# A change to a kernel

A Trainium2 kernel in Tile for eight cores. Each change is traced through the code before it is run; then its result is given, and at the end why.

## The inputs

From the reference program:

~~~python
D_MODEL = 2048
BATCH = 1
SEQ = 512
DEPTH = 1
N_META = 16
BLOCK_Q = 128
SB_HEADS = 8
SB_HEAD_DIM = 128
SB_WIDTH = SB_HEADS * SB_HEAD_DIM
DIFF_HEADS = 8
DIFF_QK_DIM = 64
DIFF_V_DIM = 2 * DIFF_QK_DIM
DIFF_QK_WIDTH = DIFF_HEADS * 2 * DIFF_QK_DIM
DIFF_WIDTH = DIFF_HEADS * DIFF_V_DIM
MIX_WIDTH = SB_WIDTH + DIFF_WIDTH
IN_SIZES = (SB_WIDTH, SB_WIDTH, SB_WIDTH, SB_WIDTH,
            DIFF_QK_WIDTH, DIFF_QK_WIDTH, DIFF_WIDTH, DIFF_WIDTH)
IN_WIDTH = 4 * SB_WIDTH + 2 * DIFF_QK_WIDTH + 2 * DIFF_WIDTH
ROPE_THETA = 500000.0
ROT_DIM = DIFF_QK_DIM // 4
RMS_EPS = 1e-6
SUBLN_EPS = 1e-5
kernel_name = "hybrid_stickbreak_diffattn_layer"
_drawn_inputs = setup_float32
def setup_float32(seed: int = 0) -> dict:
    key = jax.random.key(0)
    ks = jax.random.split(key, 13)
    f32 = jnp.float32
    x = jax.random.normal(ks[0], (BATCH, SEQ, D_MODEL), f32)
    meta = jax.random.normal(ks[1], (N_META, D_MODEL), f32)
    norm_w = 1.0 + 0.02 * jax.random.normal(ks[2], (DEPTH, D_MODEL), f32)
    w_in = jax.random.normal(ks[3], (DEPTH, D_MODEL, IN_WIDTH), f32) * D_MODEL ** -0.5
    q_norm_w = 1.0 + 0.02 * jax.random.normal(ks[4], (DEPTH, DIFF_QK_DIM), f32)
    k_norm_w = 1.0 + 0.02 * jax.random.normal(ks[5], (DEPTH, DIFF_QK_DIM), f32)
    lambda_q1 = 0.1 * jax.random.normal(ks[6], (DEPTH, DIFF_QK_DIM), f32)
    lambda_k1 = 0.1 * jax.random.normal(ks[7], (DEPTH, DIFF_QK_DIM), f32)
    lambda_q2 = 0.1 * jax.random.normal(ks[8], (DEPTH, DIFF_QK_DIM), f32)
    lambda_k2 = 0.1 * jax.random.normal(ks[9], (DEPTH, DIFF_QK_DIM), f32)
    subln_w = 1.0 + 0.02 * jax.random.normal(ks[10], (DEPTH, DIFF_V_DIM), f32)
    w_out = jax.random.normal(ks[11], (DEPTH, MIX_WIDTH, D_MODEL), f32) * MIX_WIDTH ** -0.5
    return {"x": x, "meta": meta, "norm_w": norm_w, "w_in": w_in,
            "q_norm_w": q_norm_w, "k_norm_w": k_norm_w,
            "lambda_q1": lambda_q1, "lambda_k1": lambda_k1,
            "lambda_q2": lambda_q2, "lambda_k2": lambda_k2,
            "subln_w": subln_w, "w_out": w_out}
def setup_float32(seed=0):
    import zlib
    import numpy as np
    out = dict(_drawn_inputs(seed))
    spreads = {}
    factors = {'norm_w': 3.761,
     'q_norm_w': 8.0,
     'k_norm_w': 8.0,
     'lambda_q1': 6.971,
     'lambda_k2': 8.0,
     'subln_w': 22.897}
    for name, (base, spread) in spreads.items():
        noise = np.random.default_rng([zlib.crc32(name.encode()), seed]).standard_normal(out[name].shape)
        drawn = base * np.exp(spread * noise) if base else spread * noise
        out[name] = __import__('jax').numpy.asarray(drawn.astype(out[name].dtype))
    for name, factor in factors.items():
        out[name] = (out[name] * factor).astype(out[name].dtype)
    return out
def setup_inputs():
    return {k: jnp.asarray(v).astype(jnp.bfloat16) for k, v in setup_float32(0).items()}
~~~

## The kernel

This version passes the check below.

~~~python
import math
import ml_dtypes
import numpy as np
from concourse import mybir
import concourse.bass as bass
AF = mybir.ActivationFunctionType
ALU = mybir.AluOpType
AX = mybir.AxisListType
BF = mybir.dt.bfloat16
FH = mybir.dt.float16
F32 = mybir.dt.float32
def input_shard_spec():
    return {"w_out": (None, None, ("core_a", "core_b", "hbm"))}
def _consts():
    pos = np.arange(528, dtype=np.float64)
    inv = 500000.0 ** (-np.arange(0, 16, 2, dtype=np.float64) / 16)
    ang = pos[:, None] * inv[None, :]
    c, s = np.cos(ang), np.sin(ang)
    row = np.concatenate([c, c, -s, s], axis=1)
    tab = np.zeros((128, 5, 32), np.float32)
    for b in range(4):
        tab[:, b] = row[16 + 128 * b:16 + 128 * (b + 1)]
    tab[112:, 4] = row[:16]
    ident = np.eye(128, dtype=np.float32)
    q = np.arange(128)[:, None]
    k = np.arange(128)[None, :]
    m_sb = np.where(k < q, 0.0, -1e30).astype(np.float32)
    m_df = np.where(k <= q, 0.0, -1e30).astype(np.float32)
    sel = np.zeros((128, 128), np.float32)
    for p in range(128):
        sel[p, 112 + p // 8] = 1.0
    cst = np.concatenate([ident, m_sb, m_df, sel], axis=1)
    return tab.reshape(128, 160), cst.astype(ml_dtypes.bfloat16)
def kernel(tc, ins, outs):
    nc = tc.nc
    x, meta, w, wo, out = ins["x"], ins["meta"], ins["w_in"], ins["w_out"], outs[0]
    tab_np, cst_np = _consts()
    tab_d = nc.inline_tensor(tab_np)
    cst_d = nc.inline_tensor(cst_np)
    lam_init = 0.8 - 0.6 * math.exp(0.0)
    SEGS = [(0, 1), (4, 5), (2, 6), (3, 7)]
    with tc.sbuf_pool(name="sbuf", bufs=1) as pool, tc.sbuf_pool(name="work", bufs=2) as wk, \
            tc.psum_pool(name="pst", bufs=2) as pst, tc.psum_pool(name="psa", bufs=3) as psa, \
            tc.psum_pool(name="pss", bufs=1) as pss, tc.psum_pool(name="psm", bufs=1) as psm:
        pid = nc.sync.partition_id()
        xs = pool.tile([128, 4, 2048], BF, name="xs")
        wt = pool.tile([128, 16, 8, 128], BF, name="wt")
        mt = pool.tile([16, 2048], BF, name="mt")
        mt8 = pool.tile([128, 256], BF, name="mt8")
        cst = pool.tile([128, 512], BF, name="cst")
        ident, m_sb, m_df, sel = (cst[:, i * 128:(i + 1) * 128] for i in range(4))
        idh = pool.tile([128, 128], FH, name="idh")
        tab = pool.tile([128, 5, 2, 16], F32, name="tab")
        nwr = pool.tile([16, 128], BF, name="nwr")
        wq = pool.tile([128, 64], BF, name="wq")
        wkn = pool.tile([128, 64], BF, name="wkn")
        lv = pool.tile([128, 4, 64], BF, name="lv")
        sub = pool.tile([128, 1], BF, name="sub")
        subc = pool.tile([128, 1], F32, name="subc")
        Ss = [pool.tile([128, 17 + 128 * (b + 1)], F32, name=f"S{b}") for b in range(4)]
        wot = pool.tile([128, 16, 256], BF, name="wot")
        xres = pool.tile([128, 4, 256], BF, name="xres")
        xv = x[0].rearrange("(b p) d -> p b d", p=128)
        wv = w[0].rearrange("(k p) (s c) -> p k s c", p=128, s=8)
        nc.scalar.dma_start(out=cst[:, 0:128], in_=cst_d[:, 0:128])
        nc.scalar.dma_start(out=nwr[:], in_=ins["norm_w"][0].rearrange("(k p) -> k p", p=128))
        nc.scalar.dma_start(out=mt[:], in_=meta[:, :])
        def load_w(p, k0, k1):
            for g in SEGS[p]:
                nc.sync.dma_start(out=wt[:, k0:k1, g, :], in_=wv[:, k0:k1, g, bass.ds(pid * 128, 128)])
        def load_x(dc):
            nc.sync.dma_start(out=xs[:, :, dc * 256:(dc + 1) * 256], in_=xv[:, :, dc * 256:(dc + 1) * 256])
        load_x(0)
        load_w(0, 0, 2)
        load_x(1)
        load_w(0, 2, 4)
        load_x(2)
        load_x(3)
        load_w(0, 4, 8)
        load_x(4)
        load_x(5)
        load_w(0, 8, 12)
        load_x(6)
        load_x(7)
        load_w(0, 12, 16)
        nc.sync.dma_start(out=cst[:, 128:512], in_=cst_d[:, 128:512])
        nc.sync.dma_start(out=tab[:].rearrange("p a b c -> p (a b c)"), in_=tab_d[:, :])
        load_w(1, 0, 8)
        load_w(1, 8, 16)
        for p in (2, 3):
            for k0 in range(0, 16, 8):
                load_w(p, k0, k0 + 8)
        nc.sync.dma_start(out=xres[:], in_=xv[:, :, bass.ds(pid * 256, 256)])
        nc.sync.dma_start(out=wot[:], in_=wo[0].rearrange("(t p) c -> p t c", p=128))
        mhalf = pool.tile([128, 8], F32, name="mhalf")
        one = pool.tile([128, 1], F32, name="one")
        half = pool.tile([128, 1], F32, name="half")
        nwT = pool.tile([128, 16], F32, name="nwT")
        xTm = pool.tile([128, 16, 16], FH, name="xTm")
        mraw = pool.tile([128, 4, 128], FH, name="mraw")
        aws = [pool.tile([128, 240 + 128 * b + 16], BF, name=f"aw{b}") for b in range(4)]
        wws = [pool.tile([128, 240 + 128 * b + 16], BF, name=f"ww{b}") for b in range(4)]
        xT = pool.tile([128, 16, 512], FH, name="xT")
        ssq = pool.tile([128, 4, 3], F32, name="ssq")
        qk = pool.tile([128, 5, 5, 128], FH, name="qk")
        qkT = pool.tile([128, 5, 5, 128], FH, name="qkT")
        vv = pool.tile([128, 5, 2, 128], BF, name="vv")
        gss = pool.tile([128, 5, 4], F32, name="gss")
        rst = pool.tile([128, 5, 4], F32, name="rst")
        rr = pool.tile([128, 8], F32, name="rr")
        ms = pool.tile([128, 8], F32, name="ms")
        mss = pool.tile([128, 1], F32, name="mss")
        mssb = pool.tile([128, 1], BF, name="mssb")
        msl = pool.tile([128, 1], BF, name="msl")
        sst = pool.tile([128, 4], F32, name="sst")
        epsr = pool.tile([128, 8], F32, name="epsr")
        hr = pool.tile([128, 4], F32, name="hr")
        ls = pool.tile([128, 2], F32, name="ls")
        le = pool.tile([128, 2], F32, name="le")
        nlam = pool.tile([128, 1], F32, name="nlam")
        mps = psm.tile([128, 2, 16], F32, name="mps")
        acc1 = [psa.tile([128, 2, 256], F32, name="acc") for _ in range(2)]
        def wseg(k, p):
            a, b = SEGS[p]
            return wt[:, k, a:b + 1:(b - a), :]
        def transx(k):
            tp = pst.tile([128, 512], BF, name="tp")
            for b in range(4):
                nc.tensor.transpose(tp[:, b * 128:(b + 1) * 128], xs[:, b, k * 128:(k + 1) * 128], ident)
            nc.vector.tensor_scalar_mul(xT[:, k, :], tp[:], nwT[:, k:k + 1])
        def squares(b, i, on_act):
            sl = (slice(0, 1024), slice(1024, 1536), slice(1536, 2048))[i]
            j = wk.tile([128, 1024], BF, name="junka" if on_act else "junkd")
            j = j[:, 0:sl.stop - sl.start]
            if on_act:
                nc.scalar.activation(j, xs[:, b, sl], AF.Square, accum_out=ssq[:, b, i:i + 1])
            else:
                nc.vector.scalar_tensor_tensor(j, xs[:, b, sl], 1.0, xs[:, b, sl], ALU.mult, ALU.mult,
                                               accum_out=ssq[:, b, i:i + 1])
        ET = mybir.EngineType
        with tc.manual_schedule(engines={ET.PE, ET.Activation, ET.DVE, ET.Pool}):
            nc.scalar.preload_act_table_set("exp_and_others")
            for t_, v_ in ((mhalf, -0.5), (one, 1.0), (half, 0.5), (ms, 1.0), (gss, 1.0)):
                nc.vector.memset(t_[:], v_)
            nc.gpsimd.memset(mraw[:], 0.0)
            nc.gpsimd.dma_start(out=mt8[:], in_=meta.rearrange("t (c d) -> (t c) d", c=8))
            for tl in aws + wws:
                nc.gpsimd.memset(tl[:, 0:112], 0.0)
            for b in range(4):
                nc.gpsimd.memset(Ss[b][:, 16 + 128 * (b + 1):17 + 128 * (b + 1)], 1.0)
            nc.gpsimd.memset(qk[:, 0:4, 2, 64:128], 0.0)
            nc.gpsimd.memset(qk[:, 0:4, 4, 0:64], 0.0)
            nc.gpsimd.dma_start(out=wq[:], in_=ins["q_norm_w"][0].partition_broadcast(128))
            nc.gpsimd.dma_start(out=wkn[:], in_=ins["k_norm_w"][0].partition_broadcast(128))
            for i, n in enumerate(["lambda_q1", "lambda_k1", "lambda_q2", "lambda_k2"]):
                nc.gpsimd.dma_start(out=lv[:, i, :], in_=ins[n][0].partition_broadcast(128))
            nc.gpsimd.dma_start(out=sub[:], in_=ins["subln_w"].rearrange("o p -> p o"))
            tpn = pst.tile([128, 512], BF, name="tp")
            nc.tensor.transpose(tpn[:, 0:16], nwr[:], ident[:16, :16])
            nc.vector.tensor_copy(nwT[:], tpn[:, 0:16])
            nc.vector.tensor_copy(idh[:], ident)
            transx(0)
            tpm = pst.tile([128, 16, 16], BF, name="tp")
            for k in range(16):
                nc.tensor.transpose(tpm[:, k, :], mt[:, k * 128:(k + 1) * 128], ident[:16, :16])
            nc.vector.tensor_mul(xTm[:], tpm[:], nwT[:].unsqueeze(2).broadcast_to([128, 16, 16]))
            transx(1)
            for k in range(16):
                for b in range(4):
                    nc.tensor.matmul(acc1[b // 2][:, b % 2, :], xT[:, k, b * 128:(b + 1) * 128], wseg(k, 0),
                                     start=(k == 0 and b % 2 == 0), stop=(k == 15), skip_group_check=True)
                nc.tensor.matmul(mps[:, 0, :], wt[:, k, 1, :], xTm[:, k, :], start=(k == 0), stop=(k == 15),
                                 skip_group_check=True)
                if k < 14:
                    transx(k + 2)
                if k == 4:
                    j2 = wk.tile([128, 256], BF, name="j2")
                    nc.scalar.activation(j2[:], mt8[:], AF.Square, scale=1.0 / 16, accum_out=mss[:])
                if 5 <= k <= 8:
                    squares(k - 5, 0, True)
                if k == 10:
                    for b in range(4):
                        squares(b, 1, True)
                if k == 13:
                    for b in range(4):
                        squares(b, 2, True)
                if k == 9:
                    nc.vector.tensor_copy(mssb[:], mss[:])
                    nc.vector.tensor_sub(msl[:], mss[:], mssb[:])
                if k == 15:
                    mtp = pst.tile([128, 1], F32, name="tp")
                    nc.tensor.matmul(mtp[:], sel, mssb[:], start=True, stop=False)
                    nc.tensor.matmul(mtp[:], sel, msl[:], start=False, stop=True)
                    nc.vector.tensor_scalar(ms[:, 4:5], mtp[:], 256.0 / 2048, 1e-6, ALU.mult, ALU.add)
            nc.vector.tensor_reduce(sst[:], ssq[:], AX.X, ALU.add)
            nc.vector.tensor_scalar(ms[:, 0:4], sst[:], 1.0 / 2048, 1e-6, ALU.mult, ALU.add)
            nc.gpsimd.tensor_tensor(rr[:, 0:5], ms[:, 0:5], mhalf[:, 0:5], ALU.pow)
            nc.vector.tensor_scalar_mul(epsr[:], ms[:], 1e-6)
            nc.vector.tensor_scalar_mul(wq[:], wq[:], 0.125)
            nc.vector.tensor_scalar_mul(subc[:], sub[:], 1.0 - lam_init)
            lj = wk.tile([128, 2, 64], F32, name="lj")
            for i in range(2):
                nc.vector.scalar_tensor_tensor(lj[:, i, :], lv[:, 2 * i, :], 1.0, lv[:, 2 * i + 1, :], ALU.mult,
                                               ALU.mult, accum_out=ls[:, i:i + 1])
            nc.scalar.activation(le[:], ls[:], AF.Exp)
            nc.vector.tensor_sub(nlam[:], le[:, 1:2], le[:, 0:1])
            nc.vector.tensor_scalar_add(nlam[:], nlam[:], -lam_init)
            nc.vector.tensor_scalar_mul(hr[:], rr[:, 0:4], 0.5)
            for b in range(4):
                src = acc1[b // 2][:, b % 2, :].rearrange("p (s c) -> p s c", s=2)
                if b < 2:
                    nc.scalar.activation(qk[:, b, 0:2, :], src, AF.Copy, scale=rr[:, b:b + 1])
                else:
                    nc.vector.tensor_scalar_mul(qk[:, b, 0:2, :], src, rr[:, b:b + 1])
        acc = {}
        def proj(key, p, b, k0, k1):
            if k0 == 0:
                acc[key] = psa.tile([128, 256], F32, name="acc")
            for k in range(k0, k1):
                nc.tensor.matmul(acc[key][:], xT[:, k, b * 128:(b + 1) * 128], wseg(k, p),
                                 start=(k == 0), stop=(k == 15))
        def rope(v, b, a, n):
            t1 = wk.tile([128, a, n, 16], F32, name="t1")
            t2 = wk.tile([128, a, n, 16], F32, name="t2")
            cb = tab[:, b, 0:1, :].unsqueeze(1).broadcast_to([128, a, n, 16])
            sbt = tab[:, b, 1:2, :].unsqueeze(1).broadcast_to([128, a, n, 16])
            nc.vector.tensor_mul(t1[:], v, cb)
            nc.vector.tensor_mul(t2[:, :, :, 0:8], v[:, :, :, 8:16], sbt[:, :, :, 0:8])
            nc.vector.tensor_mul(t2[:, :, :, 8:16], v[:, :, :, 0:8], sbt[:, :, :, 8:16])
            nc.vector.tensor_add(v, t1[:], t2[:])
        def diff_norm(b, src, gs):
            for g in gs:
                j = wk.tile([128, 64], F32, name="jg")
                nc.scalar.activation(j[:], src(g), AF.Square, accum_out=gss[:, b, g:g + 1])
            nc.vector.tensor_scalar(gss[:, b, :], gss[:, b, :], 1.0 / 64, epsr[:, b:b + 1], ALU.mult, ALU.add)
            nc.gpsimd.tensor_tensor(rst[:, b, gs[0]:4], gss[:, b, gs[0]:4], mhalf[:, gs[0]:4], ALU.pow)
            qkb = qk[:, b, :, :].rearrange("p s (c d) -> p (s c) d", c=2)
            SL = [4, 9, 6, 7]
            for g in gs:
                nc.vector.scalar_tensor_tensor(qkb[:, SL[g], :], src(g), rst[:, b, g:g + 1], wq[:] if g < 2 else wkn[:],
                                               ALU.mult, ALU.mult)
            if len(gs) == 4:
                rope(qkb[:, 4:10, 0:16].rearrange("p (a x) d -> p a x d", x=3)[:, :, 0:3:2, :], b, 2, 2)
            else:
                rope(qkb[:, 6:8, 0:16].unsqueeze(1), b, 1, 2)
        def M2(b, h):
            proj(("d", b), 1, b, h * 8, h * 8 + 8)
            if h == 0:
                return
            a = acc[("d", b)]
            diff_norm(b, lambda g: a[:, g * 64:(g + 1) * 64], [0, 1, 2, 3])
        def TQ(b):
            tp = pst.tile([128, 5, 128], FH, name="tp")
            for s in range(5):
                nc.tensor.transpose(tp[:, s, :], qk[:, b, s, :], idh[:])
            nc.scalar.copy(qkT[:, b, :, :], tp[:])
        def KMa():
            for k in range(16):
                nc.tensor.matmul(mps[:, 1, :], wt[:, k, 5, :], xTm[:, k, :], start=(k == 0), stop=(k == 15),
                                 skip_group_check=True)
            nc.vector.tensor_copy(mraw[:, 0:2, 112:128], mps[:])
        def KMb():
            mnp = pst.tile([128, 2, 128], FH, name="tp")
            for s in range(2):
                nc.tensor.transpose(mnp[:, s, :], mraw[:, s, :], idh[:])
            nc.scalar.activation(qk[:, 4, 1, :], mnp[:, 0, :], AF.Copy, scale=rr[:, 4:5])
            diff_norm(4, lambda g: mnp[:, 1, (g - 2) * 64:(g - 1) * 64], [2, 3])
        def KMc():
            tp = pst.tile([128, 2, 128], FH, name="tp")
            for i, s in enumerate((1, 3)):
                nc.tensor.transpose(tp[:, i, :], qk[:, 4, s, :], idh[:])
            nc.vector.tensor_copy(qkT[:, 4, 1:4:2, 112:128], tp[:, :, 112:128])
        def VMa():
            mps2 = psm.tile([128, 2, 16], F32, name="mps")
            for s in (0, 1):
                for k in range(16):
                    nc.tensor.matmul(mps2[:, s, :], wt[:, k, SEGS[2][s], :], xTm[:, k, :], start=(k == 0),
                                     stop=(k == 15), skip_group_check=True)
            nc.vector.tensor_copy(mraw[:, 2:4, 112:128], mps2[:])
        def VMb():
            mnp = pst.tile([128, 2, 128], FH, name="tp")
            for s in range(2):
                nc.tensor.transpose(mnp[:, s, :], mraw[:, 2 + s, :], idh[:])
            nc.scalar.activation(vv[:, 0, :, :], mnp[:], AF.Copy, scale=rr[:, 4:5])
        def M3(b, h):
            proj(("v", b), 2, b, h * 8, h * 8 + 8)
            if h == 1:
                nc.scalar.activation(vv[:, b + 1, :, :], acc[("v", b)][:].rearrange("p (s c) -> p s c", s=2), AF.Copy,
                                     scale=rr[:, b:b + 1])
        scn = [0]
        e5s, es, ss = {}, {}, {}
        def scores(b, qs, ks, mask):
            n = 128 * (b + 1)
            if b == 3:
                sc = pss.tile([128, 1024], F32, name=f"scw{scn[0]}", offset=0)
                o = 496
            else:
                sc = pss.tile([128, 512], F32, name=f"sc{scn[0]}", offset=2048 * (scn[0] % 2))
                o = 0
            scn[0] += 1
            lq = qkT[:, b, qs, :]
            nc.tensor.matmul(sc[:, o:o + 16], lq, qkT[:, 4, ks, 112:128], start=True, stop=(b == 3),
                             skip_group_check=True)
            nc.tensor.matmul(sc[:, o + 16:o + 16 + n], lq, qkT[:, 0:b + 1, ks, :], start=(b == 3), stop=False,
                             skip_group_check=True)
            nc.tensor.matmul(sc[:, o + n - 112:o + 16 + n], ident, mask, start=False, stop=True, skip_group_check=True)
            return sc[:, o:o + 16 + n]
        def SS(b):
            L = 16 + 128 * (b + 1)
            sc = scores(b, 0, 1, m_sb)
            t = wk.tile([128, 528], F32, name="t")
            nc.scalar.activation(t[:, 0:L], sc, AF.Tanh, scale=-0.5 / math.sqrt(128.0))
            kp = wk.tile([128, 528], F32, name="kp")
            nc.scalar.activation(kp[:, 0:L], t[:, 0:L], AF.Identity, scale=0.5, bias=half[:])
            S = Ss[b]
            nc.vector.tensor_tensor_scan(out=S[:, 0:L][:, ::-1], data0=kp[:, 0:L][:, ::-1],
                                         data1=one[:].broadcast_to([128, L]), initial=1.0,
                                         op0=ALU.mult, op1=ALU.mult)
            eng = nc.vector if b == 3 else nc.gpsimd
            eng.tensor_tensor(aws[b][:, 112:112 + L], S[:, 1:L + 1], S[:, 0:L], ALU.subtract)
        def SD(b, c):
            L = 16 + 128 * (b + 1)
            sc = scores(b, 2 + 2 * c, 3, m_df)
            mx = wk.tile([128, 1], F32, name="mx")
            nc.vector.tensor_reduce(mx[:], sc, AX.X, ALU.max, negate=True)
            e = es[b, c] = wk.tile([128, 528], BF, name=f"e{c}")
            s = ss[b, c] = wk.tile([128, 1], F32, name=f"s{c}")
            nc.scalar.activation(e[:, 0:L], sc, AF.Exp, bias=mx[:], accum_out=s[:])
            if c == 1:
                ri = wk.tile([128, 1], F32, name="ri")
                nc.vector.reciprocal(ri[:], s[:])
                cf = wk.tile([128, 1], F32, name="cf")
                nc.vector.scalar_tensor_tensor(cf[:], ss[b, 0][:], nlam[:], ri[:], ALU.mult, ALU.mult)
                nc.vector.scalar_tensor_tensor(wws[b][:, 112:112 + L], e[:, 0:L], cf[:], es[b, 0][:, 0:L],
                                               ALU.mult, ALU.add)
                e5 = e5s[b] = pool.tile([128, 1], F32, name=f"e5{b}")
                nc.vector.scalar_tensor_tensor(e5[:], ss[b, 0][:], 1e-5, ss[b, 0][:], ALU.mult, ALU.mult)
        gates = pool.tile([128, 4, 256], F32, name="gates")
        mixT = pool.tile([128, 4, 256], BF, name="mixT")
        mixall = [pool.tile([128, 8, 256], BF, name=f"mixall{b}") for b in range(4)]
        yb = pool.tile([128, 4, 256], BF, name="yb")
        yall = [pool.tile([128, 8, 256], BF, name=f"yall{b}") for b in range(4)]
        sTs, mixs = {}, {}
        def M4(b, h):
            proj(("g", b), 3, b, h * 8, h * 8 + 8)
            if h == 1:
                a = acc[("g", b)]
                tg = wk.tile([128, 256], F32, name="tg")
                nc.scalar.activation(tg[:], a[:], AF.Tanh, scale=hr[:, b:b + 1])
                nc.vector.scalar_tensor_tensor(gates[:, b, :], tg[:], 1.0, a[:], ALU.add, ALU.mult)
        def T(b):
            for vi, src in ((0, aws[b]), (1, wws[b])):
                tp = pst.tile([128, 5, 128], BF, name="tp")
                sT = sTs[b, vi] = wk.tile([128, 5, 128], BF, name=f"sT{vi}")
                n = b + 2
                for c in range(n):
                    nc.tensor.transpose(tp[:, c, :], src[:, c * 128:(c + 1) * 128], ident)
                if vi == 0:
                    nc.vector.tensor_copy(sT[:, 0:n, :], tp[:, 0:n, :])
                else:
                    nc.scalar.copy(sT[:, 0:n, :], tp[:, 0:n, :])
        def PV(b):
            n = b + 2
            o = psa.tile([128, 256], F32, name="acc")
            for vi in (1, 0):
                for c in range(n):
                    nc.tensor.matmul(o[:, vi * 128:(vi + 1) * 128], sTs[b, vi][:, c, :], vv[:, c, vi, :],
                                     start=(c == 0), stop=(c == n - 1))
            mix = mixs[b] = wk.tile([128, 256], BF, name="mix")
            jo = wk.tile([128, 128], F32, name="jo")
            os_ = wk.tile([128, 1], F32, name="os")
            nc.scalar.activation(jo[:], o[:, 128:256], AF.Square, accum_out=os_[:])
            nc.vector.scalar_tensor_tensor(mix[:, 0:128], o[:, 0:128], hr[:, b:b + 1], gates[:, b, 0:128],
                                           ALU.mult, ALU.mult)
            nc.vector.scalar_tensor_tensor(os_[:], os_[:], 1.0 / 128, e5s[b][:], ALU.mult, ALU.add)
            ro = wk.tile([128, 1], F32, name="ro")
            nc.gpsimd.tensor_tensor(ro[:], os_[:], mhalf[:, 0:1], ALU.pow)
            nc.vector.tensor_mul(ro[:], ro[:], hr[:, b:b + 1])
            nc.vector.scalar_tensor_tensor(mix[:, 128:256], o[:, 128:256], ro[:], gates[:, b, 128:256],
                                           ALU.mult, ALU.mult)
        def MT(b):
            tp = pst.tile([128, 2, 128], BF, name="tp")
            for j in range(2):
                nc.tensor.transpose(tp[:, j, :], mixs[b][:, j * 128:(j + 1) * 128], ident)
            nc.scalar.copy(mixT[:, b, 0:128], tp[:, 0, :])
            nc.vector.tensor_scalar_mul(mixT[:, b, 128:256], tp[:, 1, :], subc[:])
            cc.remote_dma_broadcast_einops(mixall[b][:], mixT[:, b, :], remote_sem=sems[b], repeat="R p f -> S p R f")
            cc.wait_inc(sems[b], 16, acquire=[mixall[b][:]])
        def O(b):
            y = psa.tile([128, 256], F32, name="acc")
            for i in range(16):
                j, r = i // 8, i % 8
                nc.tensor.matmul(y[:], mixall[b][:, r, j * 128:(j + 1) * 128], wot[:, j * 8 + r, :],
                                 start=(i == 0), stop=(i == 15))
            nc.vector.tensor_add(yb[:, b, :], y[:], xres[:, b, :])
            cc.remote_dma_broadcast_einops(yall[b][:], yb[:, b, :], remote_sem=sems[4 + b], repeat="R p f -> S p R f")
            cc.wait_inc(sems[4 + b], 16, acquire=[yall[b][:]])
        with tc.collective(replica_groups=[list(range(8))],
                           shared_outs=[t[:] for t in mixall] + [t[:] for t in yall], sems=8) as cc:
            sems = cc.sems
            with tc.manual_schedule(engines={ET.PE, ET.Pool}):
                M2(0, 0), M2(1, 0), M2(0, 1), KMa(), M2(1, 1), KMb(), M2(2, 0), M2(2, 1), TQ(0), M2(3, 0), M2(3, 1)
                TQ(1), KMc(), VMa(), M3(0, 0), TQ(2), M3(0, 1), VMb(), TQ(3), SS(3), M3(1, 0), SD(3, 0), M3(1, 1)
                SD(3, 1), M3(2, 0), SS(2), M3(2, 1), SD(2, 0), M3(3, 0), SD(2, 1), M3(3, 1), SS(1), M4(3, 0)
                SD(1, 0), T(3), M4(3, 1), SD(1, 1), PV(3), M4(2, 0), SS(0), T(2), M4(2, 1), SD(0, 0), MT(3)
                SD(0, 1), PV(2), M4(1, 0), T(1), M4(1, 1), MT(2), PV(1), O(3), M4(0, 0), T(0), M4(0, 1), MT(1)
                PV(0), O(2), MT(0), O(1), O(0)
        for b in (3, 2, 1, 0):
            nc.sync.dma_start(out=out[0, b * 128:(b + 1) * 128, :], in_=yall[b][:].rearrange("p r c -> p (r c)"))
~~~

## The check

Each version is built for the chip and then run in the instruction-level simulator with its race detector on. The run must end, and the outputs must be finite and agree with the reference within bounds. A version can fail by a data race, a semaphore race, a deadlock, NaN or inf, wrong values, a read of memory that it has not written, or a refusal by the build. The simulator fills memory that was never written with NaN and refuses most reads of bytes that still belong to an earlier tile. Tile gives a tile its slot at its first write; tiles of one tag take their slots in the order in which the code first writes them, while other ready work may be reordered; a deadlock over slots is found when the kernel is built.

## Change 1, to the kernel above

~~~diff
--- before.py
+++ after.py
@@ -29,7 +29,7 @@
     sel = np.zeros((128, 128), np.float32)
     for p in range(128):
         sel[p, 112 + p // 8] = 1.0
-    cst = np.concatenate([ident, m_sb, m_df, sel], axis=1)
+    cst = np.concatenate([ident, sel, m_sb, m_df], axis=1)
     return tab.reshape(128, 160), cst.astype(ml_dtypes.bfloat16)
 def kernel(tc, ins, outs):
     nc = tc.nc
@@ -38,7 +38,7 @@
     tab_d = nc.inline_tensor(tab_np)
     cst_d = nc.inline_tensor(cst_np)
     lam_init = 0.8 - 0.6 * math.exp(0.0)
-    SEGS = [(0, 1), (4, 5), (2, 6), (3, 7)]
+    SEGS = [(4, 5), (0, 1), (2, 6), (3, 7)]
     with tc.sbuf_pool(name="sbuf", bufs=1) as pool, tc.sbuf_pool(name="work", bufs=2) as wk, \
             tc.psum_pool(name="pst", bufs=2) as pst, tc.psum_pool(name="psa", bufs=3) as psa, \
             tc.psum_pool(name="pss", bufs=1) as pss, tc.psum_pool(name="psm", bufs=1) as psm:
@@ -48,7 +48,7 @@
         mt = pool.tile([16, 2048], BF, name="mt")
         mt8 = pool.tile([128, 256], BF, name="mt8")
         cst = pool.tile([128, 512], BF, name="cst")
-        ident, m_sb, m_df, sel = (cst[:, i * 128:(i + 1) * 128] for i in range(4))
+        ident, sel, m_sb, m_df = (cst[:, i * 128:(i + 1) * 128] for i in range(4))
         idh = pool.tile([128, 128], FH, name="idh")
         tab = pool.tile([128, 5, 2, 16], F32, name="tab")
         nwr = pool.tile([16, 128], BF, name="nwr")
@@ -62,7 +62,7 @@
         xres = pool.tile([128, 4, 256], BF, name="xres")
         xv = x[0].rearrange("(b p) d -> p b d", p=128)
         wv = w[0].rearrange("(k p) (s c) -> p k s c", p=128, s=8)
-        nc.scalar.dma_start(out=cst[:, 0:128], in_=cst_d[:, 0:128])
+        nc.scalar.dma_start(out=cst[:, 0:256], in_=cst_d[:, 0:256])
         nc.scalar.dma_start(out=nwr[:], in_=ins["norm_w"][0].rearrange("(k p) -> k p", p=128))
         nc.scalar.dma_start(out=mt[:], in_=meta[:, :])
         def load_w(p, k0, k1):
@@ -83,10 +83,11 @@
         load_x(6)
         load_x(7)
         load_w(0, 12, 16)
-        nc.sync.dma_start(out=cst[:, 128:512], in_=cst_d[:, 128:512])
+        load_w(1, 0, 8)
         nc.sync.dma_start(out=tab[:].rearrange("p a b c -> p (a b c)"), in_=tab_d[:, :])
-        load_w(1, 0, 8)
-        load_w(1, 8, 16)
+        load_w(1, 8, 12)
+        load_w(1, 12, 16)
+        nc.sync.dma_start(out=cst[:, 256:512], in_=cst_d[:, 256:512])
         for p in (2, 3):
             for k0 in range(0, 16, 8):
                 load_w(p, k0, k0 + 8)
@@ -152,9 +153,6 @@
             nc.gpsimd.memset(qk[:, 0:4, 4, 0:64], 0.0)
             nc.gpsimd.dma_start(out=wq[:], in_=ins["q_norm_w"][0].partition_broadcast(128))
             nc.gpsimd.dma_start(out=wkn[:], in_=ins["k_norm_w"][0].partition_broadcast(128))
-            for i, n in enumerate(["lambda_q1", "lambda_k1", "lambda_q2", "lambda_k2"]):
-                nc.gpsimd.dma_start(out=lv[:, i, :], in_=ins[n][0].partition_broadcast(128))
-            nc.gpsimd.dma_start(out=sub[:], in_=ins["subln_w"].rearrange("o p -> p o"))
             tpn = pst.tile([128, 512], BF, name="tp")
             nc.tensor.transpose(tpn[:, 0:16], nwr[:], ident[:16, :16])
             nc.vector.tensor_copy(nwT[:], tpn[:, 0:16])
@@ -169,49 +167,40 @@
                 for b in range(4):
                     nc.tensor.matmul(acc1[b // 2][:, b % 2, :], xT[:, k, b * 128:(b + 1) * 128], wseg(k, 0),
                                      start=(k == 0 and b % 2 == 0), stop=(k == 15), skip_group_check=True)
-                nc.tensor.matmul(mps[:, 0, :], wt[:, k, 1, :], xTm[:, k, :], start=(k == 0), stop=(k == 15),
+                nc.tensor.matmul(mps[:, 0, :], wt[:, k, 5, :], xTm[:, k, :], start=(k == 0), stop=(k == 15),
                                  skip_group_check=True)
+                if k == 13:
+                    for b in range(3):
+                        squares(b, 2, True)
+                    squares(3, 2, False)
+                    nc.vector.tensor_reduce(sst[:], ssq[:], AX.X, ALU.add)
+                    nc.vector.tensor_scalar(ms[:, 0:4], sst[:], 1.0 / 2048, 1e-6, ALU.mult, ALU.add)
+                    nc.gpsimd.tensor_tensor(rr[:, 0:5], ms[:, 0:5], mhalf[:, 0:5], ALU.pow)
+                    nc.vector.tensor_scalar_mul(epsr[:], ms[:], 1e-6)
                 if k < 14:
                     transx(k + 2)
                 if k == 4:
                     j2 = wk.tile([128, 256], BF, name="j2")
                     nc.scalar.activation(j2[:], mt8[:], AF.Square, scale=1.0 / 16, accum_out=mss[:])
                 if 5 <= k <= 8:
-                    squares(k - 5, 0, True)
+                    squares(k - 5, 0, k < 8)
                 if k == 10:
                     for b in range(4):
-                        squares(b, 1, True)
-                if k == 13:
-                    for b in range(4):
-                        squares(b, 2, True)
+                        squares(b, 1, b < 3)
                 if k == 9:
                     nc.vector.tensor_copy(mssb[:], mss[:])
                     nc.vector.tensor_sub(msl[:], mss[:], mssb[:])
-                if k == 15:
+                if k == 10:
                     mtp = pst.tile([128, 1], F32, name="tp")
                     nc.tensor.matmul(mtp[:], sel, mssb[:], start=True, stop=False)
                     nc.tensor.matmul(mtp[:], sel, msl[:], start=False, stop=True)
                     nc.vector.tensor_scalar(ms[:, 4:5], mtp[:], 256.0 / 2048, 1e-6, ALU.mult, ALU.add)
-            nc.vector.tensor_reduce(sst[:], ssq[:], AX.X, ALU.add)
-            nc.vector.tensor_scalar(ms[:, 0:4], sst[:], 1.0 / 2048, 1e-6, ALU.mult, ALU.add)
-            nc.gpsimd.tensor_tensor(rr[:, 0:5], ms[:, 0:5], mhalf[:, 0:5], ALU.pow)
-            nc.vector.tensor_scalar_mul(epsr[:], ms[:], 1e-6)
+            nc.vector.tensor_copy(mraw[:, 1, 112:128], mps[:, 0, :])
+            for i, n in enumerate(["lambda_q1", "lambda_k1", "lambda_q2", "lambda_k2"]):
+                nc.gpsimd.dma_start(out=lv[:, i, :], in_=ins[n][0].partition_broadcast(128))
+            nc.gpsimd.dma_start(out=sub[:], in_=ins["subln_w"].rearrange("o p -> p o"))
             nc.vector.tensor_scalar_mul(wq[:], wq[:], 0.125)
-            nc.vector.tensor_scalar_mul(subc[:], sub[:], 1.0 - lam_init)
-            lj = wk.tile([128, 2, 64], F32, name="lj")
-            for i in range(2):
-                nc.vector.scalar_tensor_tensor(lj[:, i, :], lv[:, 2 * i, :], 1.0, lv[:, 2 * i + 1, :], ALU.mult,
-                                               ALU.mult, accum_out=ls[:, i:i + 1])
-            nc.scalar.activation(le[:], ls[:], AF.Exp)
-            nc.vector.tensor_sub(nlam[:], le[:, 1:2], le[:, 0:1])
-            nc.vector.tensor_scalar_add(nlam[:], nlam[:], -lam_init)
             nc.vector.tensor_scalar_mul(hr[:], rr[:, 0:4], 0.5)
-            for b in range(4):
-                src = acc1[b // 2][:, b % 2, :].rearrange("p (s c) -> p s c", s=2)
-                if b < 2:
-                    nc.scalar.activation(qk[:, b, 0:2, :], src, AF.Copy, scale=rr[:, b:b + 1])
-                else:
-                    nc.vector.tensor_scalar_mul(qk[:, b, 0:2, :], src, rr[:, b:b + 1])
         acc = {}
         def proj(key, p, b, k0, k1):
             if k0 == 0:
@@ -243,33 +232,67 @@
                 rope(qkb[:, 4:10, 0:16].rearrange("p (a x) d -> p a x d", x=3)[:, :, 0:3:2, :], b, 2, 2)
             else:
                 rope(qkb[:, 6:8, 0:16].unsqueeze(1), b, 1, 2)
-        def M2(b, h):
-            proj(("d", b), 1, b, h * 8, h * 8 + 8)
-            if h == 0:
-                return
-            a = acc[("d", b)]
+        def D(b):
+            a = acc1[b // 2][:, b % 2, :]
             diff_norm(b, lambda g: a[:, g * 64:(g + 1) * 64], [0, 1, 2, 3])
-        def TQ(b):
-            tp = pst.tile([128, 5, 128], FH, name="tp")
-            for s in range(5):
+        def consts():
+            nc.vector.tensor_scalar_mul(subc[:], sub[:], 1.0 - lam_init)
+            lj = wk.tile([128, 2, 64], F32, name="lj")
+            for i in range(2):
+                nc.vector.scalar_tensor_tensor(lj[:, i, :], lv[:, 2 * i, :], 1.0, lv[:, 2 * i + 1, :], ALU.mult,
+                                               ALU.mult, accum_out=ls[:, i:i + 1])
+            nc.scalar.activation(le[:], ls[:], AF.Exp)
+            nc.vector.tensor_sub(nlam[:], le[:, 1:2], le[:, 0:1])
+            nc.vector.tensor_scalar_add(nlam[:], nlam[:], -lam_init)
+        sacc = {}
+        def S(b, h):
+            if b == 0 and h == 0:
+                sacc[0] = psa.tile([128, 2, 256], F32, name="acc")
+            if b == 2 and h == 0:
+                sacc[1] = pss.tile([128, 2, 256], F32, name="sacc", offset=0)
+            for k in range(h * 8, h * 8 + 8):
+                nc.tensor.matmul(sacc[b // 2][:, b % 2, :], xT[:, k, b * 128:(b + 1) * 128], wseg(k, 1),
+                                 start=(k == 0 and b % 2 == 0), stop=(k == 15), skip_group_check=True)
+            if h == 1 and b % 2 == 1:
+                for c in (b - 1, b):
+                    src = sacc[b // 2][:, c % 2, :].rearrange("p (s c) -> p s c", s=2)
+                    if c % 2 == 0:
+                        nc.scalar.activation(qk[:, c, 0:2, :], src, AF.Copy, scale=rr[:, c:c + 1])
+                    else:
+                        nc.vector.tensor_scalar_mul(qk[:, c, 0:2, :], src, rr[:, c:c + 1])
+        def TD(b):
+            tp = pst.tile([128, 3, 128], FH, name="tp")
+            for s in range(3):
+                nc.tensor.transpose(tp[:, s, :], qk[:, b, 2 + s, :], idh[:])
+            if b % 2:
+                nc.scalar.copy(qkT[:, b, 2:5, :], tp[:])
+            else:
+                nc.vector.tensor_copy(qkT[:, b, 2:5, :], tp[:])
+        def TS(b):
+            tp = pst.tile([128, 2, 128], FH, name="tp")
+            for s in range(2):
                 nc.tensor.transpose(tp[:, s, :], qk[:, b, s, :], idh[:])
-            nc.scalar.copy(qkT[:, b, :, :], tp[:])
-        def KMa():
+            if b % 2 == 0:
+                nc.scalar.copy(qkT[:, b, 0:2, :], tp[:])
+            else:
+                nc.vector.tensor_copy(qkT[:, b, 0:2, :], tp[:])
+        def KDb():
+            mnp = pst.tile([128, 128], FH, name="tp")
+            nc.tensor.transpose(mnp[:], mraw[:, 1, :], idh[:])
+            diff_norm(4, lambda g: mnp[:, (g - 2) * 64:(g - 1) * 64], [2, 3])
+        def KSa():
             for k in range(16):
-                nc.tensor.matmul(mps[:, 1, :], wt[:, k, 5, :], xTm[:, k, :], start=(k == 0), stop=(k == 15),
+                nc.tensor.matmul(mps[:, 1, :], wt[:, k, 1, :], xTm[:, k, :], start=(k == 0), stop=(k == 15),
                                  skip_group_check=True)
-            nc.vector.tensor_copy(mraw[:, 0:2, 112:128], mps[:])
-        def KMb():
-            mnp = pst.tile([128, 2, 128], FH, name="tp")
-            for s in range(2):
-                nc.tensor.transpose(mnp[:, s, :], mraw[:, s, :], idh[:])
-            nc.scalar.activation(qk[:, 4, 1, :], mnp[:, 0, :], AF.Copy, scale=rr[:, 4:5])
-            diff_norm(4, lambda g: mnp[:, 1, (g - 2) * 64:(g - 1) * 64], [2, 3])
-        def KMc():
-            tp = pst.tile([128, 2, 128], FH, name="tp")
-            for i, s in enumerate((1, 3)):
-                nc.tensor.transpose(tp[:, i, :], qk[:, 4, s, :], idh[:])
-            nc.vector.tensor_copy(qkT[:, 4, 1:4:2, 112:128], tp[:, :, 112:128])
+            nc.vector.tensor_copy(mraw[:, 0, 112:128], mps[:, 1, :])
+        def KSb():
+            mnp = pst.tile([128, 128], FH, name="tp")
+            nc.tensor.transpose(mnp[:], mraw[:, 0, :], idh[:])
+            nc.scalar.activation(qk[:, 4, 1, :], mnp[:], AF.Copy, scale=rr[:, 4:5])
+        def Kc(s):
+            tp = pst.tile([128, 128], FH, name="tp")
+            nc.tensor.transpose(tp[:], qk[:, 4, s, :], idh[:])
+            nc.vector.tensor_copy(qkT[:, 4, s, 112:128], tp[:, 112:128])
         def VMa():
             mps2 = psm.tile([128, 2, 16], F32, name="mps")
             for s in (0, 1):
@@ -399,11 +422,12 @@
                            shared_outs=[t[:] for t in mixall] + [t[:] for t in yall], sems=8) as cc:
             sems = cc.sems
             with tc.manual_schedule(engines={ET.PE, ET.Pool}):
-                M2(0, 0), M2(1, 0), M2(0, 1), KMa(), M2(1, 1), KMb(), M2(2, 0), M2(2, 1), TQ(0), M2(3, 0), M2(3, 1)
-                TQ(1), KMc(), VMa(), M3(0, 0), TQ(2), M3(0, 1), VMb(), TQ(3), SS(3), M3(1, 0), SD(3, 0), M3(1, 1)
-                SD(3, 1), M3(2, 0), SS(2), M3(2, 1), SD(2, 0), M3(3, 0), SD(2, 1), M3(3, 1), SS(1), M4(3, 0)
-                SD(1, 0), T(3), M4(3, 1), SD(1, 1), PV(3), M4(2, 0), SS(0), T(2), M4(2, 1), SD(0, 0), MT(3)
-                SD(0, 1), PV(2), M4(1, 0), T(1), M4(1, 1), MT(2), PV(1), O(3), M4(0, 0), T(0), M4(0, 1), MT(1)
+                S(0, 0), D(0), S(1, 0), KDb(), D(1), S(2, 0), D(2), S(3, 0), D(3), consts()
+                S(0, 1), S(1, 1), KSa(), TD(0), Kc(3), S(2, 1), TD(1), KSb(), S(3, 1)
+                TS(0), TD(2), TS(1), Kc(1), VMa(), M3(0, 0), TS(3), TD(3), TS(2), SS(3), M3(0, 1), VMb(), SD(3, 0)
+                M3(1, 0), SD(3, 1), M3(1, 1), SS(2), M3(2, 0), SD(2, 0), M3(2, 1), SD(2, 1), M3(3, 0), SS(1), M3(3, 1)
+                SD(1, 0), M4(3, 0), T(3), SD(1, 1), M4(3, 1), PV(3), SS(0), M4(2, 0), T(2), SD(0, 0), M4(2, 1)
+                SD(0, 1), MT(3), PV(2), M4(1, 0), T(1), M4(1, 1), MT(2), PV(1), O(3), M4(0, 0), T(0), M4(0, 1), MT(1)
                 PV(0), O(2), MT(0), O(1), O(0)
         for b in (3, 2, 1, 0):
             nc.sync.dma_start(out=out[0, b * 128:(b + 1) * 128, :], in_=yall[b][:].rearrange("p r c -> p (r c)"))
~~~

### Trace

1. The diff in order.
 - `_consts`: columns become ident, sel, m_sb, m_df.
 - `SEGS`: passes 0 and 1 swap, so (4,5) comes first and (0,1) second.
 - `cst` views reordered; the scalar-queue DMA covers columns 0:256, a later sync DMA 256:512. `load_w(1, 8, 16)` is cut in two.
 - Lambda and `sub` DMAs move after the k loop.
 - Loop: `mps[:, 0]` uses segment 5; some `squares` go to VectorE (tag `junkd`); the statistics move to k == 13, `mtp` to k == 10.
 - After the loop: `mraw[:, 1]` copy added; lambda arithmetic and the `qk` evacuation leave.
 - `M2`, `TQ`, `KMa/b/c` give way to `D`, `consts`, `S`, `TD`, `TS`, `KDb`, `KSa`, `KSb`, `Kc`; `sacc[0]` sits in tag `acc`, `sacc[1]` in `pss` at offset 0.
 - The call schedule is rewritten.

2. Constants. The array is `[ident, sel, m_sb, m_df]` and the views unpack in that order at 0, 128, 256, 384. `sel` is now written by the early DMA and read at k == 10; the masks are written by the 256:512 DMA and first read in `SS(3)`. All four views have a writer.

3. Weights. `wseg(k, 0)` is `wt[:, k, 4:6:1, :]`, `wseg(k, 1)` is `0:2:1`. `load_w(0, ...)` covers k 0:2, 2:4, 4:8, 8:12, 12:16 for segments 4 and 5, so `wt[:, k, 5, :]` is there in the loop. `load_w(1, ...)` covers 0:8, 8:12, 12:16 for segments 0 and 1, which `S` and `KSa` read.

4. Does `ssq` hold all twelve entries at the reduce? Column 0: k = 5, 6, 7 on ScalarE for b = 0..2, k = 8 on VectorE for b = 3. Column 1: k = 10, b = 0..2 ScalarE, b = 3 VectorE. Column 2: the k == 13 block, before `tensor_reduce`. Full. The VectorE form has two SBUF bf16 inputs both starting at partition 0 and an F32 `accum_out`. Slices are 1024, 512, 512 against a 1024-wide `junkd`. That tag adds 2 × 2048 = 4096 bytes. The named pool tiles come to about 154.5 KB and the work tags to about 34 KB, near 189 KB of roughly 208 KiB, so space holds.

5. Is `ms[:, 4:5]` ready for `rr[:, 0:5]` at k == 13? `mss` is produced at k = 4, `mssb` and `msl` at k = 9, `mtp` at k = 10 followed by `tensor_scalar(ms[:, 4:5], ...)`. Then k = 13 writes `ms[:, 0:4]`, `rr` and `epsr`. The order is right, and `epsr[:, 4]` reads the finished value.

6. Can the loop deadlock over `tp` (two slots)? At k = 10 PE writes transx(12), then `mtp`, which takes transx(11)'s slot; that slot was drained on VectorE at k = 9, ahead of `mssb`/`msl`. At k = 11 transx(13) takes transx(12)'s slot, drained before `squares(3, 1, False)`. At k = 13 VectorE waits for ScalarE's squares, which wait only for x loads, then drains transx(15); PE needs that at k = 15. Every wait points backwards.

7. `mps`. The loop fills `[:, 0]`; the added copy moves it to `mraw[:, 1, 112:128]`. `KSa` later starts on `[:, 1]` with `start`. The Trainium skill's PSUM page says such a start clears bits over the whole bank, not data. Group 0 is already closed and adds nothing more, so its values stand; the copy's read and the later write are ordered as accesses of one tile. Rows of `mraw` outside 112:128 are zeroed by the GpSimd memset.

8. `S` accumulation. `S(0,0)`: k = 0 starts bank `sacc[0]`, columns 0:256, through k = 7. `S(1,0)`: columns 256:512, no start. Are its bits clear? Yes: the single start cleared the bank and b = 0 set only its own columns, so k = 0 overwrites. `S(0,1)` and `S(1,1)` continue with k 8..15 and no start, so sums survive the interleaving. `S(2,·)`, `S(3,·)` repeat this in `sacc[1]`. Evacuation comes at h = 1, b odd, for both halves.

9. PSUM space: `pst` 2, `psa` 3, `psm` 1, `pss` 2 banks (`scw` is 4096 bytes), 8 in all. `sacc[1]` is 2048 bytes at offset 0, inside `pss`. `scw0` overlaps it; `SS(3)` comes after `S(3,1)`, and the evacuation feeds `TS(2)`/`TS(3)`, which PE runs before `SS(3)`. So PE order and those data dependencies put the reads before the overwrite.

10. `acc` slots: acc1[0], acc1[1], sacc[0], then v0 needs acc1[0]'s slot. Its readers are `D(0)` and `D(1)`, whose inputs are complete by k = 15; their Pool steps sit at D(0), KDb, D(1). KDb's Pool `pow` waits for PE's transpose after `S(1,0)`, well before `M3(0,0)`. v1 needs `D(2)`/`D(3)`, v2 the `sacc[0]` evacuation; all precede on Pool and PE. No cycle.

11. Does `D` compute the same numbers? acc1 columns are q0 q1 k0 k1 by 64, from segments 4 and 5; `SL = [4, 9, 6, 7]` gives slots 2, 4, 3, 3. `epsr` makes the norm independent of `rr`. `KDb` indexes `(g-2)*64` within 128 columns, g = 2, 3. In rows below 112, `ms` is 1e-6, epsr 1e-12, the power about 1e6, times zero: finite. Each VectorE operation has one PSUM input; GpSimd sees only SBUF.

12. Producers of `qkT`: `TD` for 0..3 writes 2:5, `TS` for 0..3 writes 0:2, `Kc(3)` follows `KDb`, `Kc(1)` follows `KSb`. By `SS(3)` all have been issued. `SS` binds a local `S = Ss[b]`, which does not hide the function elsewhere. No removed name is still called.

13. `consts` runs before any `SD`; `lv` and `sub` DMAs are issued in the first region, so `nlam` and `subc` have writers. `VMb` and the `M3` calls precede `PV(3)`. The tail keeps `MT(3)` ahead of `PV(1)`, so `mix`'s two slots recycle; `T(2)` follows `PV(3)` and `T(1)` follows `PV(2)`, so the `sT` slots recycle as well.

14. Forecast: nothing followed through to a fault. The riskiest new access is `sacc[1]` at `pss` offset 0 under a name of its own beneath `scw0`; `TS(2)` and `TS(3)` before `SS(3)` close it, with a remainder of doubt about slot handling between names.

Verdict before the run: it passes the check (chance of passing: 86 in 100).

### Result

The version passed the check.

## Why change 1 passed

A near version read memory that it had not written, or went out of bounds:

~~~text
concourse.bass_interp.WorkerFailure: Worker process crashed during simulation: 1 (exit code 1), 2 (exit code 1), 3 (exit code 1), 4 (exit code 1), 5 (exit code 1), 6 (exit code 1), 7 (exit code 1), 8 (exit code 1)
Worker 1 raised RuntimeError: Attempt to read data for sbuf tensor ssq_189 (id: 40) accessed memory that's partially uninitialized
(The other workers' errors are in this exception's `raised`, and on stderr.)
~~~

From that version to this one:

~~~diff
--- before.py
+++ after.py
@@ -171,4 +171,6 @@
                                  skip_group_check=True)
                 if k == 13:
+                    for b in range(3):
+                        squares(b, 2, True)
                     squares(3, 2, False)
                     nc.vector.tensor_reduce(sst[:], ssq[:], AX.X, ALU.add)
@@ -186,7 +188,4 @@
                     for b in range(4):
                         squares(b, 1, b < 3)
-                if k == 13:
-                    for b in range(3):
-                        squares(b, 2, True)
                 if k == 9:
                     nc.vector.tensor_copy(mssb[:], mss[:])
~~~

The easiest place to break was the early statistics. The change pulls `nc.vector.tensor_reduce(sst[:], ssq[:], AX.X, ALU.add)` from after the k loop into it, at k == 13, and that read takes in all twelve entries of `ssq`. Eight are written by k = 10. The last four, column 2, come from `squares(b, 2, True)` for b = 0..2 and `squares(3, 2, False)`.

In this version the lines `for b in range(3):` / `squares(b, 2, True)` stand above the reduce, with only `squares(3, 2, False)` between, inside the same `if k == 13:` block, so those writes are traced first and the reduce depends on them.

In the near version the three ScalarE calls stood in a second `if k == 13:` block further down, after the reduce in the code. Tile takes dependencies from the order in which accesses are traced, so the reduce had no writer to wait for on `ssq[:, 0:3, 2]`. The message names `ssq_189` as "partially uninitialized", which fits nine entries written of twelve. The only lines that differ are these calls, so the tie is firm. The rule, that a read waits only for writes traced before it, comes from the Tile model; the refusal of unwritten bytes comes from the simulator.

The trace in hindsight. The forecast was right. Step 4 decided it: it placed the column 2 squares in "the k == 13 block, before `tensor_reduce`" and counted all twelve entries, the exact point the near version gets wrong. Step 14 ranked another access, `sacc[1]` in `pss`, as the riskiest; the near run shows the `ssq` order was one move of two lines from failure. Step 7 names the wrong axis in "Rows of `mraw` outside 112:128": `112:128` indexes the last axis of `mraw`, so these are columns until the transpose; the GpSimd memset zeroes the whole tile, so its conclusion holds. The pass settles the doubt about `sacc[1]` under `scw0` in the simulator; a chip was not run.

To carry over. When a reduction is moved earlier in an unrolled loop, list every writer of each element it reads and check that each is traced above it, including writers in another `if` of the same iteration.
